# A change to a kernel

A Trainium2 kernel in Tile for eight cores. Each change is traced through the code before it is run; then its result is given, and at the end why.

## The inputs

From the reference program:

~~~python
D_MODEL = 2048
BATCH = 1
SEQ = 256
DEPTH = 1
N_META = 16
HEAD_DIM = 64
RWKV_HEADS = 16
RWKV_WIDTH = RWKV_HEADS * HEAD_DIM
FOX_HEADS = 16
FOX_WIDTH = FOX_HEADS * HEAD_DIM
DECAY_LORA = 96
AAA_LORA = 96
GATE_LORA = 256
D_FF = -(-8 * D_MODEL // (3 * 256)) * 256
Q_BLOCK = 128
RMS_EPS = 1e-6
GN_EPS = 64e-5
ATTN_SCALE = HEAD_DIM ** -0.5
RWKV_SPLITS = (RWKV_WIDTH, 2 * RWKV_WIDTH, 3 * RWKV_WIDTH,
               3 * RWKV_WIDTH + DECAY_LORA, 3 * RWKV_WIDTH + DECAY_LORA + AAA_LORA)
RWKV_COLS = 3 * RWKV_WIDTH + DECAY_LORA + AAA_LORA + GATE_LORA
FOX_SPLITS = (FOX_WIDTH, 2 * FOX_WIDTH, 3 * FOX_WIDTH)
FOX_COLS = 3 * FOX_WIDTH + FOX_HEADS
N_IN = RWKV_COLS + FOX_COLS + 2 * D_MODEL
kernel_name = 'hybrid_rwkv7_fox_meta_gated_block'
F32 = jnp.float32
_drawn_inputs = setup_float32
def setup_float32(seed: int = 0) -> dict:
    key = jax.random.key(0)
    ks = jax.random.split(key, 24)
    nrm = lambda k, shape, scale: jax.random.normal(k, shape, F32) * scale
    Dp = DEPTH
    return {
        'x': nrm(ks[0], (BATCH, SEQ, D_MODEL), 1.0),
        'meta_tokens': nrm(ks[1], (N_META, D_MODEL), 1.0),
        'norm1_g': 1.0 + nrm(ks[2], (Dp, D_MODEL), 0.05),
        'w_in': nrm(ks[3], (Dp, D_MODEL, N_IN), D_MODEL ** -0.5),
        'rwkv_mu': jax.random.uniform(ks[4], (Dp, RWKV_COLS), F32, 0.0, 1.0),
        'rwkv_w0': jax.random.uniform(ks[5], (Dp, RWKV_WIDTH), F32, -5.0, -1.0),
        'rwkv_w2': nrm(ks[6], (Dp, DECAY_LORA, RWKV_WIDTH), 0.5 * DECAY_LORA ** -0.5),
        'rwkv_a0': nrm(ks[7], (Dp, RWKV_WIDTH), 0.1),
        'rwkv_a2': nrm(ks[8], (Dp, AAA_LORA, RWKV_WIDTH), 0.5 * AAA_LORA ** -0.5),
        'rwkv_g2': nrm(ks[9], (Dp, GATE_LORA, RWKV_WIDTH), GATE_LORA ** -0.5),
        'rwkv_k_k': 0.85 + nrm(ks[10], (Dp, RWKV_WIDTH), 0.05),
        'rwkv_k_a': 1.0 + nrm(ks[11], (Dp, RWKV_WIDTH), 0.05),
        'rwkv_r_k': nrm(ks[12], (Dp, RWKV_HEADS, HEAD_DIM), 0.1),
        'rwkv_gn_w': 1.0 + nrm(ks[13], (Dp, RWKV_WIDTH), 0.05),
        'rwkv_gn_b': nrm(ks[14], (Dp, RWKV_WIDTH), 0.01),
        'fox_q_norm_g': 1.0 + nrm(ks[15], (Dp, HEAD_DIM), 0.05),
        'fox_k_norm_g': 1.0 + nrm(ks[16], (Dp, HEAD_DIM), 0.05),
        'fox_f_bias': jax.random.uniform(ks[17], (Dp, FOX_HEADS), F32, 1.0, 4.0),
        'w_branch_a': nrm(ks[18], (Dp, RWKV_WIDTH, D_MODEL), RWKV_WIDTH ** -0.5),
        'w_branch_b': nrm(ks[19], (Dp, FOX_WIDTH, D_MODEL), FOX_WIDTH ** -0.5),
        'w_o': nrm(ks[20], (Dp, D_MODEL, D_MODEL), D_MODEL ** -0.5),
        'norm2_g': 1.0 + nrm(ks[21], (Dp, D_MODEL), 0.05),
        'w_gate_up': nrm(ks[22], (Dp, D_MODEL, 2 * D_FF), D_MODEL ** -0.5),
        'w_down': nrm(ks[23], (Dp, D_FF, D_MODEL), D_FF ** -0.5),
    }
def setup_float32(seed=0):
    import zlib
    import numpy as np
    out = dict(_drawn_inputs(seed))
    spreads = {}
    factors = {'rwkv_w2': 6.449,
     'rwkv_a0': 4.238,
     'rwkv_k_k': 21.54,
     'rwkv_k_a': 3.464,
     'rwkv_gn_w': 3.502,
     'rwkv_gn_b': 28.693,
     'fox_q_norm_g': 7.979,
     'fox_k_norm_g': 5.95}
    for name, (base, spread) in spreads.items():
        noise = np.random.default_rng([zlib.crc32(name.encode()), seed]).standard_normal(out[name].shape)
        drawn = base * np.exp(spread * noise) if base else spread * noise
        out[name] = __import__('jax').numpy.asarray(drawn.astype(out[name].dtype))
    for name, factor in factors.items():
        out[name] = (out[name] * factor).astype(out[name].dtype)
    return out
def setup_inputs():
    return {k: jnp.asarray(v).astype(jnp.bfloat16) for k, v in setup_float32(0).items()}
~~~

## The kernel

This version passes the check below. Parts that the changes do not touch are left out, as marked.

~~~python
import ml_dtypes
import numpy as np
import concourse.bass as bass
from concourse import mybir
BF = mybir.dt.bfloat16
HF = mybir.dt.float16
F32 = mybir.dt.float32
ACT = mybir.ActivationFunctionType
ALU = mybir.AluOpType
AX = mybir.AxisListType
GROUPS = [list(range(8))]
ALL = ("core_a", "core_b", "hbm")
D = 2048
L = 272
KD = 16
DFF = 5632
FH = 704
C_R, C_K, C_V, C_LORA = 0, 1024, 2048, 3072
C_FQ, C_FK, C_FV, C_F, C_G = 3520, 4544, 5568, 6592, 6608
EXPC = float(np.exp(-0.5)) * 0.5
SEG = [(0, 16, 0), (16, 128, 17), (144, 128, 146)]
def input_shard_spec():
    return {
        "rwkv_w0": (None, ALL), "rwkv_w2": (None, None, ALL), "rwkv_a0": (None, ALL),
        "rwkv_a2": (None, None, ALL), "rwkv_g2": (None, None, ALL), "rwkv_k_k": (None, ALL),
        "rwkv_k_a": (None, ALL), "rwkv_r_k": (None, ALL, None), "rwkv_gn_w": (None, ALL),
        "rwkv_gn_b": (None, ALL), "w_branch_a": (None, None, ALL), "w_branch_b": (None, None, ALL),
        "w_o": (None, None, ALL), "norm2_g": (None, ALL), "w_down": (None, None, ALL),
        "x": (None, ALL, None),
    }
# ... lines 31 to 45 left out
def kernel(tc, ins, outs):
    nc = tc.nc
    pid = nc.partition_id()
# ... lines 49 to 57 left out
    with ExitStack() as es:
# ... lines 59 to 64 left out
        def T(name, shape, dt=BF):
            return sb.tile(shape, dt, name=name)
        TP = T
        def PZ(shape=(128, 272), dt=F32):
            return psz.tile(list(shape), dt, name="z")
        def PW(shape=(128, 512), dt=F32):
            return psw.tile(list(shape), dt, name="w")
        def PM(shape=(128, 512), dt=F32):
            return psm.tile(list(shape), dt, name="m")
        def PT(shape=(128, 512), dt=F32):
            return pst.tile(list(shape), dt, name="t")
        mm = nc.tensor.matmul
        V, A, G = nc.vector, nc.scalar, nc.gpsimd
        LNEXP, TANH = "natural_log_exp_and_others", "exp_and_others"
# ... lines 79 to 81 left out
        def nosync(i, before):
            tc.add_manual_dep(i.ins, before.ins.name, mybir.DependencyInfo(
                mybir.DependencyClass.NoSync, mybir.DependencyReason.DATA), reason="table order")
        def rsqrt(out, in_, scale=1.0, eps=None, behind=None):
            n = in_.shape[0]
            if eps is None:
                ln = A.activation(out, in_, ACT.Ln, scale=scale)
            else:
                ln = A.activation(out, in_, ACT.Ln, scale=scale, bias=epst[0:n, eps:eps + 1])
            if behind is not None:
                nosync(ln, behind)
            return A.activation(out, out, ACT.Exp, scale=-0.5)
        e2 = tc.sbuf_pool(name="e2", bufs=1)
        e2_ = e2.__enter__()
        def T2(name, shape, dt=BF):
            return e2_.tile(shape, dt, name=name)
# ... lines 98 to 102 left out
        def T(name, shape, dt=BF):
            return wp_.tile(shape, dt, name=name)
        def after(dma, trig):
            tc.add_manual_dep(dma.ins, trig.ins.name, mybir.DependencyInfo(
                mybir.DependencyClass.Sync, mybir.DependencyReason.SCHED_ONLY), reason="send first")
# ... lines 108 to 110 left out
        def warm(n):
            p = PM((128, 256))
            for i in range(n):
                mm(p[:], ident, cb[:, 0:256], start=True, stop=True)
# ... lines 115 to 124 left out
        def wload(name, c0, n, k0=0, k1=KD):
            t = wt[name]
            d = nc.sync.dma_start(out=t[:, k0:k1, :], in_=win[0, :, bass.ds(c0, n)].rearrange("(k p) m -> p k m", p=128)[:, k0:k1, :])
            return t, d
# ... lines 129 to 140 left out
        def vload(j, n):
            t, r = (vecB, j - 3) if j < 7 else (vec, j - 7)
            nc.sync.dma_start(out=t[r:r + 1, :], in_=ins[n][0:1, :])
# ... lines 144 to 172 left out
        def gather(out, in_, pattern="R p f -> S p R f"):
            s = next(sems)
            inc = cc.remote_dma_broadcast_einops(out, in_, remote_sem=s, repeat=pattern)
            t = cc.last_trigger
            cc.wait_inc(s, inc, acquire=[out])
            return t
# ... lines 179 to 232 left out
        def proj(w, c0, m, t0=0, t1=L):
            p = PZ((m, t1 - t0))
            for k in range(KD):
                mm(p[:], w[:, k, c0:c0 + m], xT[:, k, t0:t1], start=(k == 0), stop=(k == KD - 1))
            return p
        def shifted(name, w, c0, m, j, out=None, p=None, dve=False):
# ... lines 239 to 244 left out
            o_ = t if out is None else out
            fin_i = V.scalar_tensor_tensor(o_[:, 1:L], p[:, 0:L - 1], svA[0:m, j:j + 1], t[:, 1:L], ALU.mult, ALU.add)
            if out is not None:
                G.tensor_copy(out[:, 0:1], t[:, 0:1])
# ... lines 249 to 252 left out
        for k in range(KD):
            mm(plf[:], w_lora[:, k, :], xT[:, k, :], start=(k == 0), stop=(k == KD - 1))
            if k == 9:
# ... lines 256 to 259 left out
                om = T("om", [128, 4], F32)
                om_i = V.tensor_scalar(om[:], svA[:], -1.0, 1.0, ALU.mult, ALU.add)
        zl_i = shifted("zl", w_lora, 0, 64, 3, zlb, plf)
        gather(loA[:], zlb[:])
        fs = slice(64, 80)
        fraw, fa = T("fraw", [128, L], F32), T("fa", [128, L], F32)
        fmin = fraw
        V.tensor_copy(fraw[fs, :], plf[64:80, :])
        w_r, d = wload("w_r", pid * 128 + C_R, 128, 12, KD)
        after(d, zl_i)
        w_v, d = wload("w_v", pid * 128 + C_V, 128)
        nc.sync.dma_start(out=vec[5:6, 0:64], in_=ins["fox_q_norm_g"][0:1, :])
        nc.sync.dma_start(out=vec[6:7, 0:64], in_=ins["fox_k_norm_g"][0:1, :])
# ... lines 273 to 275 left out
        vload(8, "rwkv_gn_b")
        w_fq, _ = wload("w_fq", pid * 128 + C_FQ, 128)
        xr = TP("xr", [32, 8, 256])
        nc.sync.dma_start(out=xr[:], in_=ins["x"][0, :, :].rearrange("t (r c) -> t r c", r=8))
        w_fk, _ = wload("w_fk", pid * 128 + C_FK, 128)
        nc.sync.dma_start(out=g2[:], in_=ins["rwkv_g2"][0].rearrange("(r p) m -> p r m", p=128))
        w_fv, _ = wload("w_fv", pid * 128 + C_FV, 128)
        selt = TP("selt", [128, 2, 128])
        nc.sync.dma_start(out=selt[:], in_=seltab[bass.ds(pid, 1), :, :].rearrange("a p (h q) -> (a p) h q", h=2))
        w_ga, _ = wload("w_ga", pid * 256 + C_G, 256)
        w_gb, _ = wload("w_gb", pid * 256 + C_G + 2048, 256)
        wb = TP("wb", [128, 8, 256])
        nc.sync.dma_start(out=wb[:], in_=ins["w_branch_b"][0].rearrange("(k p) m -> p k m", p=128))
# ... lines 289 to 297 left out
        V.tensor_copy(sv[:, 14:15], pvB[:, 4:5])
        hv = T("hv", [128, 16], F32)
        V.tensor_scalar(hv[:, 3:7], sv[:, 3:7], 0.5, None, ALU.mult)
        V.tensor_scalar(hv[:, 7:8], sv[:, 5:6], -1.0, None, ALU.mult)
        zk = shifted("zk", w_k, 0, 128, 1, p=pk)
        def S(j, p0=0, p1=128):
            return sv[p0:p1, j:j + 1]
        omka = T("omka", [128, 1], F32)
        V.tensor_scalar(omka[:], S(6), -0.5, 1.0, ALU.mult, ALU.add)
        sq = T("sq", [128, L])
        A.activation(sq[:], zk[:], ACT.Square, scale=S(5))
        tw, tg = T("tw", [64, 2, L]), g1x[:].rearrange("p (a k) t -> p a (k t)", a=2)
        A.activation(tw[:], loA[:, 0:2, :], ACT.Tanh)
        pr = PZ((128, L))
        rn = T("rn", [128, L], F32)
        for k in range(KD):
            mm(pr[:], w_r[:, k, :], xT[:, k, :], start=(k == 0), stop=(k == KD - 1))
            if k == 11:
                pn = PW((128, L))
                mm(pn[:], bd1, sq[:], start=True, stop=True)
                V.tensor_scalar(rn[:], pn[:], 1e-24, None, ALU.max)
                pu = PW((128, L))
                for i in range(2):
# ... lines 321 to 324 left out
        sd = T("sd", [128, L], F32)
        A.activation(sd[:], pu[:], ACT.Tanh, scale=0.5, bias=hv[:, 3:4])
        sa = T("sa", [128, L], F32)
        A.activation(sa[:], pa[:], ACT.Tanh, scale=0.5, bias=hv[:, 4:5])
        pre6 = A.preload_act_table_set(LNEXP)
        A.activation(rn[:], rn[:], ACT.Ln)
        V.tensor_scalar(dd[:, 1:17], sd[:, 0:16], 1.0, None, ALU.add)
        V.tensor_scalar(dd[:, 17:275].rearrange("p (c t) -> p c t", c=2)[:, :, 1:129],
                        sd[:, 16:272].rearrange("p (c t) -> p c t", c=2), 1.0, None, ALU.add)
        cum = T("cum", [128, 275], F32)
        V.tensor_tensor_scan(cum[:], rstm[:], dd[:], 0.0, ALU.mult, ALU.add)
        ag = T("ag", [128, L], F32)
        V.tensor_scalar(ag[:], sa[:], 0.5, 0.5, ALU.mult, ALU.add)
        c3 = cum[:, 17:275].rearrange("p (c t) -> p c t", c=2)
        cumr = T("cumr", [128, 275], F32)
        G.tensor_copy(cumr[:, 0:17], cum[:, 0:17])
        V.tensor_tensor(cumr[:, 17:275].rearrange("p (c t) -> p c t", c=2), c3,
                        c3[:, :, 64:65].to_broadcast([128, 2, 129]), ALU.subtract)
        G.tensor_tensor(ag[:], zk[:], ag[:], ALU.mult)
        zr = shifted("zr", w_r, 0, 128, 0, p=pr, dve=True)
        fac = T("fac", [128, L], F32)
        V.tensor_scalar(fac[:], sa[:], hv[:, 6:7], omka[:], ALU.mult, ALU.add)
        Ep, Em = T("Ep", [128, 275], F32), T("Em", [128, 275], F32)
        A.activation(Ep[:], cumr[:], ACT.Exp, scale=-EXPC)
        A.activation(rn[:], rn[:], ACT.Exp, scale=-0.5)
        em_i = A.activation(Em[:], cumr[:], ACT.Exp, scale=EXPC)
        def E3(e, off):
            return e[:, 17:275].rearrange("p (c t) -> p c t", c=2)[:, :, off:off + 128]
        def X3(x, p=slice(0, 128)):
            return x[p, 16:272].rearrange("p (c t) -> p c t", c=2)
        arc, arm = T("arc", [128, 2, 2, 128]), T("arm", [128, 16])
        bt, kt = T("bt", [128, 272]), T("kt", [128, 272])
        kf, kb, zE, zEm = T("kf", [128, L], F32), sa, sd[:, 0:256].rearrange("p (c t) -> p c t", c=2), T("zEm", [128, 16], F32)
        G.tensor_tensor(arc[:, :, 1, :], X3(zr), E3(Ep, 1), ALU.mult)
        V.scalar_tensor_tensor(zE, X3(zk), hv[:, 7:8], E3(Ep, 0), ALU.mult, ALU.mult)
        for c, c0 in ((0, 0), (1, 144)):
            c1 = 144 + 128 * c
            V.scalar_tensor_tensor(kb[:, c0:c1], ag[:, c0:c1], S(5), rn[:, c0:c1], ALU.mult, ALU.mult)
            V.tensor_tensor(arc[:, c, 0, :], zE[:, c, :], rn[:, c1 - 128:c1], ALU.mult)
            bt_i = V.tensor_tensor(bt[:, c1 - 128:c1], kb[:, c1 - 128:c1], E3(Em, 1)[:, c, :], ALU.mult)
        warm(3)
        zv = T("zv", [128, L], F32)
        zvb = T("zvb", [128, L])
        G.tensor_tensor(kf[:], zk[:], fac[:], ALU.mult)
        G.tensor_tensor(X3(kt), X3(kf), E3(Em, 1), ALU.mult)
        btm, ktm = T("btm", [128, 16]), T("ktm", [128, 16])
        G.tensor_tensor(btm[:], kb[:, 0:16], Em[:, 1:17], ALU.mult)
        G.tensor_tensor(ktm[:], kf[:, 0:16], Em[:, 1:17], ALU.mult)
        V.scalar_tensor_tensor(zEm[:], zk[:, 0:16], hv[:, 7:8], Ep[:, 0:16], ALU.mult, ALU.mult)
        arm_i = V.tensor_tensor(arm[:], zEm[:], rn[:, 0:16], ALU.mult)
        gq = T("gq", [128, 1], F32)
        front.__exit__(None, None, None)
        s_ = next(sems)
        inc = cc.remote_dma_broadcast_einops(xoc[:], xr[:], remote_sem=s_, rearrange="R P S F -> S P R F")
        cc.wait_inc(s_, inc, acquire=[xoc[:]])
        qT = T("qT", [128, 256])
        ybt = TP("ybt", [128, 256])
        gz = T("gz", [128, 3, 256], F32)
        th = TP("thg", [128, 4, 256])
        fvt = [None] * 3
        marks = {'gz': [], 'em': em_i}
        def filler():
            def piece(w, c0, t0=0, t1=L):
                p = PZ((128, t1 - t0))
                for k in range(KD):
                    mm(p[:], w[:, k, c0:c0 + 128], xT[:, k, t0:t1], start=(k == 0), stop=(k == KD - 1))
                    yield p
            def squares(p):
                n = p.shape[1]
                s = wk.tile([128, L], BF, name="fsq")
                A.activation(s[:, 0:n], p[:], ACT.Square)
                c = wk.tile([128, L], F32, name="fpc")
                V.tensor_copy(c[:, 0:n], p[:])
                return s[:, 0:n], c
            def rstd(s):
                n = s.shape[1]
                pm = PZ((128, n))
                mm(pm[:], bdm, s, start=True, stop=True)
                r = wk.tile([128, L], F32, name="frs")
                marks["ln"] = rsqrt(r[:, 0:n], pm[:], 1.0, 0, pre6)
                return r
            def values():
                for p in piece(w_fv, 0):
                    yield
                fT = T("fT", [128, L])
                A.activation(fT[:], p[:], ACT.Copy)
                yield "stop"
                pt = PZ((128, 3, 128), BF)
                for c, (s, t, o) in enumerate(SEG):
                    nc.tensor.transpose(pt[0:t, c, :], fT[:, s:s + t], ident)
                fvt[0], f12 = T("fvt0", [16, 128]), T("fvt12", [128, 2, 128])
                A.activation(f12[:], pt[:, 1:3, :], ACT.Copy)
                A.activation(fvt[0][:], pt[0:16, 0, :], ACT.Copy)
                fvt[1], fvt[2] = f12[:, 0, :], f12[:, 1, :]
                yield
            for p in piece(w_v, 0):
                yield
            tv = zv
            nosync(A.activation(tv[:], p[:], ACT.Copy, scale=om[:, 2:3]), em_i)
            nosync(V.scalar_tensor_tensor(zv[:, 1:L], p[:, 0:L - 1], svA[:, 2:3], tv[:, 1:L], ALU.mult, ALU.add), bt_i)
            G.tensor_copy(zvb[:], zv[:])
            yield "stop"
# ... lines 427 to 441 left out
            for h in range(2):
                ph = slice(64 * h, 64 * h + 64)
                V.scalar_tensor_tensor(kpd[ph, h, :], ck[ph, :], S(13, 64 * h, 64 * h + 64), r[ph, :], ALU.mult, ALU.mult)
            yield from fv_
            fb = sv[64:80, 14:15]
            nosync(A.activation(fa[fs, :], fraw[fs, :], ACT.Abs, bias=fb), marks["late"])
            nosync(G.tensor_scalar(fmin[fs, :], fraw[fs, :], fb, 0.0, ALU.add, ALU.min), marks["late"])
            A.activation(fa[fs, :], fa[fs, :], ACT.Exp, scale=-1.0)
            A.activation(fa[fs, :], fa[fs, :], ACT.Ln, bias=1.0)
            G.tensor_tensor(fmin[fs, :], fmin[fs, :], fa[fs, :], ALU.subtract)
            cc_ = fa
            V.tensor_tensor_scan(cc_[fs, :], rstm[fs, 1:2].to_broadcast([16, L]), fmin[fs, :], 0.0, ALU.mult, ALU.add)
            G.tensor_copy(chl[fs, :], cc_[fs, :])
            G.tensor_tensor(chl[96:112, :], cc_[fs, :], chl[fs, :], ALU.subtract)
            def gate(i, b=None):
                w = (w_ga, w_gb)[i // 2]
                ts = slice(0, 256) if b is None else slice(128 * b, 128 * b + 128)
                for p in piece(w, 128 * (i % 2), 16 + ts.start, 16 + ts.stop):
                    yield
                if "tanh" in marks:
                    tc.keep_in_program_order(A.activation(th[:, i, ts], p[:], ACT.Tanh, scale=0.5))
                else:
                    (V.tensor_copy if i % 2 else A.copy)(gz[:, i, ts], p[:])
                    marks["gz"].append((i, ts))
            pe = {}
            def scores(h, b):
                nk = 144 + 128 * b
                p = (PM if b else PT)((128, L))
                mm(p[:, 0:nk], qT[:, 128 * b:128 * b + 128], kpd[:, h, 0:nk], start=True, stop=False)
                mm(p[:, 0:nk], selt[:, h, :], chl[:, 0:nk], start=False, stop=False)
                mm(p[:, nk - 128:nk], ident, neg, start=False, stop=True)
                nmx, sm = T(f"nmx{h}{b}", [128, 1], F32), T(f"sm{h}{b}", [128, 1], F32)
                V.tensor_reduce(nmx[:], p[:, 0:nk], AX.X, ALU.max, negate=True)
                pe[h, b] = T(f"pe{h}{b}", [128, L])
                A.activation(pe[h, b][:, 0:nk], p[:, 0:nk], ACT.Exp, bias=nmx[:], accum_out=sm[:])
                V.reciprocal(sm[:], sm[:])
                V.tensor_scalar(pe[h, b][:, 0:nk], pe[h, b][:, 0:nk], sm[:], None, ALU.mult)
            def mix(h):
                PTc0, PTc1, PTm = T(f"PTc0{h}", [128, 256]), T(f"PTc1{h}", [128, 128]), T(f"PTm{h}", [16, 256])
                pT = (PM if h else PT)((128, 640), BF)
                for b in range(2):
                    pn_ = pe[h, b]
# ... lines 484 to 487 left out
                if h:
                    A.activation(PTc0[:], pT[:, 0:256], ACT.Copy)
                    A.activation(PTc1[:], pT[:, 256:384], ACT.Copy)
                    A.activation(PTm[:], pT[0:16, 384:640], ACT.Copy)
                else:
                    V.tensor_copy(PTc0[:], pT[:, 0:256])
                    V.tensor_copy(PTc1[:], pT[:, 256:384])
                    V.tensor_copy(PTm[:], pT[0:16, 384:640])
                return PTc0, PTc1, PTm
            def apply(po, h, PTc0, PTc1, PTm):
                ph = slice(64 * h, 64 * h + 64)
                mm(po[ph, :], fvt[1][:, ph], PTc0[:], start=True, stop=False)
                mm(po[ph, 128:256], fvt[2][:, ph], PTc1[:], start=False, stop=False)
                mm(po[ph, :], fvt[0][:, ph], PTm[:], start=False, stop=True)
            def some(g, n):
                for _ in range(n):
                    if next(g, 1) == 1:
                        return
                    yield
# ... lines 507 to 527 left out
            apply(po, 1, *mx1)
            marks["yb"] = A.activation(ybt[:], po[:], ACT.Copy)
            marks["fox"] = True
            yield
            yield from gate(3, 0)
            yield "g3"
            yield from gate(2, 1)
            yield from gate(3, 1)
        fill_ = filler()
        def F(n):
            for _ in range(n):
                u = next(fill_, None)
                if isinstance(u, str):
                    return u
        def late_vectors():
            pv = PT((128, 7), BF)
            nc.tensor.transpose(pv[:], vec[:], ident[0:7, 0:7])
            A.activation(sv[:, 7:14], pv[:], ACT.Copy)
            nosync(V.tensor_copy(sv[64:128, 12:14], sv[0:64, 12:14]), marks["late"])
            V.tensor_scalar(gq[:], S(12), 0.125, None, ALU.mult)
        R3 = [None, None]
        KMs, RBTs = [T("KM0", [128, 2, 2, 128]), T("KM1", [128, 2, 2, 128])], [T("RB0", [128, 2, 128]), T("RB1", [128, 2, 128])]
        vt, btk, ktk = [None] * 3, [None] * 3, [None] * 3
        def bcm(m):
            return m.rearrange("p (a f) -> p a f", a=1).to_broadcast([128, 2, 128])
        def half(c):
            H = (0, 1)
            def HT(n, shape=(128, 2, 128), dt=HF):
                return T(f"{n}_{c}", list(shape), dt)
            sl = slice(16 + 128 * c, 144 + 128 * c)
            pH = [PW((128, 3, 128)) for h in H]
            A1, A1T, NN, X1T = HT("A1"), HT("A1T"), HT("NN"), HT("X1T")
            rb = HT("rb", dt=BF)
            for h in H:
                ph = slice(64 * h, 64 * h + 64)
                mm(pH[h][:, 0:2, :].rearrange("p a t -> p (a t)"), bt[ph, sl], arc[ph, c, :, :].rearrange("p a t -> p (a t)"),
                   start=True, stop=True)
                mm(pH[h][:, 2, :], arc[ph, c, 0, :], bt[ph, sl], start=True, stop=True)
            for h in H:
                V.tensor_tensor(A1T[:, h, :], pH[h][:, 0, :], up_d, ALU.mult)
                V.tensor_tensor(A1[:, h, :], pH[h][:, 2, :], lo_d, ALU.mult)
                A.activation(rb[:, h, :], pH[h][:, 1, :], ACT.Copy)
            for h in H:
                marks["late"] = V.tensor_tensor(NN[:, h, :], pH[h][:, 2, :], lo_n, ALU.mult)
            if c == 0:
                late_vectors()
            yield
            p = PW((128, 2, 2, 128))
            for h in H:
                mm(p[:, 0, h, :], A1T[:, h, :], A1[:, h, :], start=True, stop=True)
                mm(p[:, 1, h, :], A1[:, h, :], A1T[:, h, :], start=True, stop=True)
            V.tensor_tensor(X1T[:], A1T[:], bcm(idh[:]), ALU.add)
            G.tensor_tensor(RBTs[c][:], rb[:], bcm(up_i), ALU.mult)
            AA2 = HT("AA2", (128, 2, 2, 128))
            A.activation(AA2[:], p[:], ACT.Copy)
            def km(h):
                pK = PW((128, 2, 128))
                ph = slice(64 * h, 64 * h + 64)
                mm(pK[:].rearrange("p a t -> p (a t)"), kt[ph, sl], arc[ph, c, :, :].rearrange("p a t -> p (a t)"),
                   start=True, stop=True)
                V.tensor_tensor(KMs[c][:, h, :, :], pK[:], cb[:, 7 * 128:9 * 128].rearrange("p (m t) -> p m t", m=2), ALU.mult)
            km(0)
            yield
            p = PW((128, 2, 2, 128))
            for h in H:
                mm(p[:, 0, h, :], AA2[:, 1, h, :], AA2[:, 0, h, :], start=True, stop=True)
                mm(p[:, 1, h, :], AA2[:, 0, h, :], AA2[:, 1, h, :], start=True, stop=True)
            AA4 = HT("AA4", (128, 2, 2, 128))
            A.activation(AA4[:], p[:], ACT.Copy)
            def xstep(name, lhs, rhs, dt=HF, add=True):
                px = PW((128, 2, 128))
                for h in H:
                    mm(px[:, h, :], lhs[:, h, :], rhs[:, h, :], start=True, stop=True)
                o = HT(name, dt=dt)
                if add:
                    V.tensor_tensor(o[:], px[:], rhs[:], ALU.add)
                else:
                    V.tensor_copy(o[:], px[:])
                return o
            X2T = xstep("X2T", AA2[:, 0], X1T)
            km(1)
            RHS = HT("RHS", dt=BF)
            def tok_v():
                pt = PT((128, 2, 128), BF)
                nc.tensor.transpose(pt[:, 0, :], zvb[:, sl], ident)
                nc.tensor.transpose(pt[:, 1, :], arc[:, c, 0, :], ident)
                vt[c + 1] = T(f"vt{c + 1}", [128, 128])
                A.activation(vt[c + 1][:], pt[:, 0, :], ACT.Copy)
                A.activation(RHS[:, :, 0:64], pt[:, 1, :].rearrange("p (h d) -> p h d", h=2), ACT.Copy)
            def tok_k():
                pt = PT((128, 2, 128), BF)
                nc.tensor.transpose(pt[:, 0, :], bt[:, sl], ident)
                nc.tensor.transpose(pt[:, 1, :], kt[:, sl], ident)
                bk = T(f"bk{c}", [128, 2, 128])
                A.activation(bk[:], pt[:], ACT.Copy)
                btk[c + 1], ktk[c + 1] = bk[:, 0, :], bk[:, 1, :]
            if c == 0:
# ... lines 625 to 629 left out
            A8 = HT("A8")
            A.activation(A8[:], p[:], ACT.Copy)
            X3T = xstep("X3T", AA4[:, 0], X2T)
            if c == 1:
# ... lines 634 to 637 left out
            for h in H:
                mm(pR[:, h, :], KMs[c][:, h, 0, :], vt[c + 1][:, 64 * h:64 * h + 64], start=True, stop=True)
            A.activation(RHS[:, :, 64:128], pR[:], ACT.Copy)
            yield
            p = PW((128, 2, 2, 128))
            for h in H:
                mm(p[:, 0, h, :], X4T[:, h, :], NN[:, h, :], start=True, stop=True)
                mm(p[:, 1, h, :], NN[:, h, :], X4T[:, h, :], start=True, stop=True)
            MM = HT("MM", (128, 2, 2, 128))
            A.activation(MM[:], p[:], ACT.Copy)
            R = xstep("R0", X4T, RHS, BF, False)
            if c == 0:
# ... lines 650 to 655 left out
            M2 = HT("M2", (128, 2, 2, 128))
            A.activation(M2[:], p[:], ACT.Copy)
            R = xstep("R1", MM[:, 1], R, BF)
            if c == 1:
# ... lines 660 to 664 left out
            M4T = HT("M4T")
            A.activation(M4T[:], p[:], ACT.Copy)
            R = xstep("R2", M2[:, 1], R, BF)
            yield
# ... lines 669 to 671 left out
        def meta():
            H = (0, 1)
            A1T, A1, XT = [T("m" + n, [16, 2, 16], HF) for n in ("A1T", "A1", "X1T")]
            AKT, RHS = T("mAKT", [16, 2, 16]), T("mRHS", [16, 2, 64])
            def b16(m):
                return m[0:16, 0:16].rearrange("p (a f) -> p a f", a=1).to_broadcast([16, 2, 16])
            for h in H:
                p = (PT if h else PM)((16, 3, 16))
                ph = slice(64 * h, 64 * h + 64)
                mm(p[:, 0, :], btm[ph, :], arm[ph, :], start=True, stop=True)
                mm(p[:, 1, :], arm[ph, :], btm[ph, :], start=True, stop=True)
                mm(p[:, 2, :], ktm[ph, :], arm[ph, :], start=True, stop=True)
                V.tensor_tensor(A1T[:, h, :], p[:, 0, :], up_s[0:16, 0:16], ALU.mult)
                V.tensor_tensor(A1[:, h, :], p[:, 1, :], lo_d[0:16, 0:16], ALU.mult)
                V.tensor_tensor(AKT[:, h, :], p[:, 2, :], up_s[0:16, 0:16], ALU.mult)
            V.tensor_tensor(XT[:], A1T[:], b16(idh[:]), ALU.add)
            yield
            m3 = T("m3", [16, 3, 128])
            pt = PT((16, 3, 128), BF)
            for i, src in enumerate((zvb, btm, ktm)):
                nc.tensor.transpose(pt[:, i, :], src[:, 0:16], ident)
            A.activation(m3[:], pt[:], ACT.Copy)
            vt[0], btk[0], ktk[0] = m3[:, 0, :], m3[:, 1, :], m3[:, 2, :]
            a, aT = A1, A1T
            for lev in range(3):
                p = PM((16, 2, 2, 16))
                for h in H:
                    mm(p[:, 0, h, :], aT[:, h, :], a[:, h, :], start=True, stop=True)
                    mm(p[:, 1, h, :], a[:, h, :], aT[:, h, :], start=True, stop=True)
                n = T(f"mAA{lev}", [16, 2, 2, 16], HF)
                V.tensor_copy(n[:], p[:])
                a, aT = n[:, 0], n[:, 1]
                yield
                p = PM((16, 2, 16))
                for h in H:
                    mm(p[:, h, :], a[:, h, :], XT[:, h, :], start=True, stop=True)
                n = T(f"mX{lev}", [16, 2, 16], HF)
                V.tensor_tensor(n[:], p[:], XT[:], ALU.add)
                XT = n
                if lev == 1:
                    pR = PW((16, 2, 64))
                    for h in H:
                        mm(pR[:, h, :], AKT[:, h, :], vt[0][:, 64 * h:64 * h + 64], start=True, stop=True)
                    A.activation(RHS[:], pR[:], ACT.Copy)
                yield
            p = PM((16, 2, 64))
            for h in H:
                mm(p[:, h, :], XT[:, h, :], RHS[:, h, :], start=True, stop=True)
            A.activation(Rm[:], p[:], ACT.Copy)
            yield
        def terms():
            rk = T("rk", [128, 256])
            G.tensor_tensor(rk[:], zr[:, 16:], kf[:, 16:], ALU.mult)
            G.tensor_scalar(rk[:], rk[:], S(9), None, ALU.mult)
            pgs = T("pgs", [128, 256], F32)
            bon = T("bon", [128, 256], F32)
            pgw = T("pgw", [128, 256], F32)
            out_terms.extend([bon, pgw])
            yield
            for i in range(2):
                tc.keep_in_program_order(A.activation(tg[64 * i:64 * i + 64, :, :], loA[:, 3 + i:7:2, 16:], ACT.Exp, scale=-1.0))
                yield
            A.activation(tg, tg, ACT.Ln, bias=1.0)
            yield
            tgb = T("tgb", [128, 2, 256])
            A.activation(tgb[:], tg, ACT.Exp, scale=-1.0)
            yield
            pg = PT((128, 256))
            for i in range(2):
                mm(pg[:], g2[:, i, :], tgb[:, i, :], start=(i == 0), stop=(i == 1))
            A.activation(pgs[:], pg[:], ACT.Copy)
            yield
            pb = PT((128, 256))
            mm(pb[:], bd1, rk[:], start=True, stop=True)
            A.activation(bon[:], pb[:], ACT.Copy)
            G.tensor_tensor(bon[:], bon[:], zv[:, 16:], ALU.mult)
            G.tensor_scalar(bon[:], bon[:], S(8), None, ALU.add)
            G.tensor_tensor(bon[:], bon[:], pgs[:], ALU.mult)
            G.tensor_scalar(pgw[:], pgs[:], S(7), None, ALU.mult)
        out_terms = []
        F(17)
        gens = [half(0), half(1), meta(), terms()]
        fills = [4, 4, 0, 0]
        while gens:
            keep = []
            for g, n in zip(gens, fills):
                if next(g, 1) is None:
                    F(n)
                    keep.append((g, n))
            gens, fills = [k[0] for k in keep], [k[1] for k in keep]
        bon, pgw = out_terms
        PH = [slice(0, 64), slice(64, 128)]
        esc = T("esc", [128, 2], F32)
        nosync(V.tensor_tensor(esc[:, 0:1], Ep[:, 16:17], Em[:, 17:18], ALU.mult), marks["late"])
        nosync(V.tensor_tensor(esc[:, 1:2], Ep[:, 145:146], Em[:, 146:147], ALU.mult), marks["late"])
        id2 = TP("id2", [32, 32])
        V.tensor_scalar(id2[:], ident[0:32, 0:32], 2.0, None, ALU.mult)
        S0 = [T("S00", [128, 64]), T("S01", [128, 64])]
        ya = TP("ya", [128, 256])
        GT = T("GT", [128, 64])
        Q = T("Q", [128, 2, 128])
        def qmix(c):
            pQ = PW((128, 128))
            for h, ph in enumerate(PH):
                mm(pQ[ph, :], R3[c][:, h, 0:64], RBTs[c][:, h, :], start=True, stop=True)
            V.tensor_tensor(Q[:, c, :], pQ[:], arc[:, c, 1, :], ALU.add)
        def outs_(c):
            cs = slice(128 * c, 128 * c + 128)
            pY = PW((128, 128))
            for h, ph in enumerate(PH):
                mm(pY[ph, :], R3[c][:, h, 64:128], RBTs[c][:, h, :], start=True, stop=False)
# ... lines 783 to 798 left out
            rgn = T(f"rgn{c}", [128, 128], F32)
            marks["rgn"] = rsqrt(rgn[:], pvv[:], 1.0, 1)
            V.tensor_tensor(cpg[:], cpg[:], rgn[:], ALU.mult)
            marks["ya"] = V.tensor_tensor(ya[:, cs], cpg[:], bon[:, cs], ALU.add)
            yield
        pG = PW((128, 64))
        for h, ph in enumerate(PH):
            mm(pG[ph, :], R3[0][:, h, 0:64], btk[1][:, ph], start=True, stop=True)
        for h, ph in enumerate(PH):
            V.tensor_tensor(GT[ph, :], pG[ph, :], ident[ph, ph], ALU.add)
        pS = PW((128, 64))
        for h, ph in enumerate(PH):
# ... lines 811 to 819 left out
        for h, ph in enumerate(PH):
# ... lines 821 to 833 left out
        next(y1)
        rgn_i, ya_i = marks["rgn"], marks["ya"]
        gather(yaA[:], ya[:])
        while "fox" not in marks:
            F(1)
        yb_i = marks["yb"]
        gather(ybA[:], ybt[:])
        pre = tc.keep_in_program_order(A.preload_act_table_set(TANH))
        nosync(pre, rgn_i)
        nosync(pre, marks["ln"])
        marks["tanh"] = True
        for i, ts in marks["gz"]:
            tc.keep_in_program_order(A.activation(th[:, i, ts], gz[:, i, ts], ACT.Tanh, scale=0.5))
        while F(1) != "g3":
            pass
        wp.__exit__(None, None, None)
        e2.__exit__(None, None, None)
        lp = es.enter_context(tc.sbuf_pool(name="late", bufs=1, reuse_waits="tile"))
        def TL(name, shape, dt=BF):
            return lp.tile(shape, dt, name=name)
        T = TL
        wg = [TL(f"wg{i}", [128, 4, 640]) for i in range(4)]
        wgu6 = TL("wgu6", [128, KD, 128])
        hdA = [TL(f"hdA{i}", [128, 8, 256]) for i in range(5)] + [TL("hdA5", [128, 8, 256])]
        fin0 = TL("fin0", [128, 8, 256])
        wu = [TL(f"wu{i}", [128, 4, 640]) for i in range(4)]
        wd = TL("wd", [128, 5, 8, 256])
        wd6 = TL("wd6", [128, 4, 256])
        fin = [fin0, TL("fin1", [128, 8, 256])]
        gu = ins["w_gate_up"][0].rearrange("(k p) m -> p k m", p=128)
        dn = ins["w_down"][0].rearrange("(r q) m -> q r m", q=FH)
        late = []
        for w, off in ((wg, 0), (wu, DFF)):
            for i in range(4):
                late.append((w[i][:], gu[:, 4 * i:4 * i + 4, bass.ds(pid * FH + off, 640)]))
        late.append((wgu6[:, :, 0:64], gu[:, :, bass.ds(pid * FH + 640, 64)]))
        late.append((wgu6[:, :, 64:128], gu[:, :, bass.ds(pid * FH + DFF + 640, 64)]))
        for i in range(5):
            late.append((wd[:, i, :, :], dn[128 * i:128 * i + 128]))
        for i in range(2):
            late.append((wd6[64 * i:64 * i + 64], dn[640:704, i::2, :]))
        late = iter(late)
        hist = []
        def flow(n, trig=None):
            for _ in range(n):
                o_, i_ = next(late)
                d = nc.sync.dma_start(out=o_, in_=i_)
                if trig is not None:
                    after(d, trig)
                    trig = None
                if len(hist) >= 2:
                    after(d, hist[-2])
                hist.append(d)
        flow(6)
        flow(2, yb_i)
        mg, h2n = [[T(f"{n}{b}", [128, 2, 128]) for b in range(2)] for n in ("mg", "h2n")]
        h2 = T("h2", [128, 2, 256], F32)
        sq2 = T("sq2", [128, 2, 256])
        TB = [slice(0, 128), slice(128, 256)]
        tt_ = {}
        def branch(i, b):
            w, y = ((wa, yaA), (wb, ybA))[i // 2]
            p = PW((128, 2, 128))
            for m in range(2):
                for k in range(8):
                    mm(p[:, m, :], w[:, k, 128 * m:128 * m + 128], y[:, k, TB[b]], start=(k == 0), stop=(k == 7))
            tt_[i, b] = T(f"t{i}{b}", [128, 2, 128], F32)
            V.scalar_tensor_tensor(tt_[i, b][:], th[:, i:i + 2, TB[b]], 1.0, p[:], ALU.add, ALU.mult)
        def merge(b):
            V.tensor_tensor(mg[b][:], tt_[0, b][:], tt_[2, b][:], ALU.add)
            gather(mgA[b], mg[b][:].rearrange("p m t -> p (m t)"))
        es.enter_context(tc.manual_schedule(engines={mybir.EngineType.DVE}))
        g2h = T("g2h", [128, 2], F32)
        V.tensor_scalar(g2h[:], sv[:, 10:12], 0.5, None, ALU.mult)
        idf = T("idf", [128, 128], F32)
        V.tensor_copy(idf[:], ident)
        branch(0, 0)
        branch(0, 1)
        branch(2, 0)
        merge(0)
        F(100)
        branch(2, 1)
        merge(1)
        po = []
        for b in range(2):
            p = PW((128, 2, 128))
            po.append(p)
            for m in range(2):
                for r in range(4):
                    mm(p[:, m, 32 * r:32 * r + 32], xoc[:, 4 * b + r, 128 * m:128 * m + 128], id2[:], start=(m == 0 and r == 0), stop=False)
        warm(3)
        for b, ts in enumerate(TB):
            p = po[b]
            g_ = mgA[b].rearrange("p r (m t) -> p r m t", m=2)
            for m in range(2):
                for k in range(KD):
                    mm(p[:, m, :], wo[:, k, 128 * m:128 * m + 128], g_[:, k // 2, k % 2, :], start=False, stop=(m == 1 and k == KD - 1))
            h2_i = V.tensor_tensor(h2n[b][:], p[:], g2h[:].rearrange("p (m o) -> p m o", o=1).to_broadcast([128, 2, 128]), ALU.mult)
            gather(h2A[:, b], h2n[b][:].rearrange("p m t -> p (m t)"))
            A.activation(sq2[:, :, ts], p[:], ACT.Square, scale=0.5)
            A.activation(h2[:, :, ts], p[:], ACT.Copy, scale=0.5)
        pss = PT((1, 256))
        pht = PM((128, 2, 256))
        def sumsq(b):
            for m in range(2):
                mm(pss[:, TB[b]], ones[:, 0:1], sq2[:, m, TB[b]], start=(m == 0), stop=(m == 1))
        def residual(b):
            for m in range(2):
                nc.tensor.transpose(pht[:, b, 128 * m:128 * m + 128], h2[:, m, TB[b]], idf[:])
        flow(9, h2_i)
        h2t = T("h2t", [128, 2, 256], F32)
        residual(0)
        sumsq(0)
        hb = h2A[:].rearrange("p b r (m t) -> p r m b t", m=2)
        def ffn_mm(p, w, c0, b):
            for k in range(KD):
                wk_ = w[k // 4][:, k % 4, c0:c0 + 128] if w is not wgu6 else w[:, k, c0:c0 + 128]
                o_, i_ = (p[:].rearrange("p (b t) -> p b t", b=2), hb[:, k // 2, k % 2]) if b is None else (p[:, TB[b]], hb[:, k // 2, k % 2, b])
                mm(o_, wk_, i_, start=(k == 0), stop=(k == KD - 1))
        def act_hidden(hd, pgt, pup, m, u0):
            g = wk.tile([128, 256], F32, name="gg")
            u = wk.tile([128, 256], F32, name="uu")
            t = wk.tile([128, 256], F32, name="tt")
            V.tensor_tensor(g[0:m, :], pgt, rst2[0:m, :], ALU.mult)
            A.activation(t[0:m, :], g[0:m, :], ACT.Tanh, scale=0.5)
            V.tensor_tensor(u[0:m, :], pup, rst2[u0:u0 + m, :], ALU.mult)
            V.scalar_tensor_tensor(t[0:m, :], t[0:m, :], 1.0, g[0:m, :], ALU.add, ALU.mult)
            V.tensor_tensor(hd, t[0:m, :], u[0:m, :], ALU.mult)
        hd = [T(f"hd{i}", [128 if i < 5 else 64, 256]) for i in range(6)]
        first = [(PZ((128, 256)), PW((128, 256))) for i in range(2)]
        for j in range(2):
            for i in range(2):
                ffn_mm(first[i][0], wg, 128 * i, j)
                ffn_mm(first[i][1], wu, 128 * i, j)
                if j == 0 and i == 0:
                    sumsq(1)
                    ssl = T("ssl", [1, 256], F32)
                    A.activation(ssl[:], pss[:], ACT.Copy)
                    gather(ssA[:], ssl[:], "R p f -> S (R p) f")
                if j == 1 and i == 0:
# ... lines 974 to 983 left out
        residual(1)
        A.activation(h2t[:], pht[:], ACT.Copy)
        col.__exit__(None, None, None)
        cc = es.enter_context(tc.collective(replica_groups=GROUPS, shared_outs=[t[:] for t in hdA[0:5] + fin] + [hdA[5][0:64]], sems=8))
        sems = iter(cc.sems)
        for i in range(6):
            if i < 2:
                pgt, pup = first[i]
            elif i < 5:
                pgt, pup = PZ((128, 256)), PW((128, 256))
                for w, p in ((wg, pgt), (wu, pup)):
                    ffn_mm(p, w, 128 * i, None)
            else:
                p = PZ((128, 256))
                ffn_mm(p, wgu6, 0, None)
            if i < 5:
                act_hidden(hd[i][:], pgt[:], pup[:], 128, 0)
            else:
                act_hidden(hd[i][:], p[0:64, :], p[64:128, :], 64, 64)
            gather(hdA[i][:] if i < 5 else hdA[i][0:64], hd[i][:])
        nc.scalar.dma_start(out=hdA[5][64:128, 0:8:2, :], in_=hdA[5][0:64, 1:8:2, :])
        def down(po, b, lo, hi):
            for i in range(lo, hi):
                for r in range(8 if i < 5 else 4):
                    w, h = (wd[:, i, r, :], hdA[i][:, r]) if i < 5 else (wd6[:, r, :], hdA[i][:, 2 * r])
                    mm(po[:], h[:, TB[b]], w, start=(i == 0 and r == 0), stop=(i == 5 and r == 3))
        po = [PW((128, 256)) for b in range(2)]
# ... lines 1011 to 1014 left out
        for q in range(2):
            ob = T(f"ob{q}", [128, 256])
            V.scalar_tensor_tensor(ob[:], po[q][:], 0.5, h2t[:, q, :], ALU.mult, ALU.add)
            gather(fin[q][:], ob[:])
            nc.scalar.dma_start(out=outs[0][0, 128 * q:128 * q + 128, :].rearrange("p (r c) -> p r c", r=8), in_=fin[q][:])
~~~

## The check

Each version is built for the chip and then run in the instruction-level simulator with its race detector on. The run must end, and the outputs must be finite and agree with the reference within bounds. A version can fail by a data race, a semaphore race, a deadlock, NaN or inf, wrong values, a read of memory that it has not written, or a refusal by the build. The simulator fills memory that was never written with NaN and refuses most reads of bytes that still belong to an earlier tile. Tile gives a tile its slot at its first write; tiles of one tag take their slots in the order in which the code first writes them, while other ready work may be reordered; a deadlock over slots is found when the kernel is built.

## Change 1, to the kernel above

~~~diff
--- before.py
+++ after.py
@@ -370,8 +370,6 @@
         btm, ktm = T("btm", [128, 16]), T("ktm", [128, 16])
         G.tensor_tensor(btm[:], kb[:, 0:16], Em[:, 1:17], ALU.mult)
         G.tensor_tensor(ktm[:], kf[:, 0:16], Em[:, 1:17], ALU.mult)
-        V.scalar_tensor_tensor(zEm[:], zk[:, 0:16], hv[:, 7:8], Ep[:, 0:16], ALU.mult, ALU.mult)
-        arm_i = V.tensor_tensor(arm[:], zEm[:], rn[:, 0:16], ALU.mult)
         gq = T("gq", [128, 1], F32)
         front.__exit__(None, None, None)
         s_ = next(sems)
@@ -555,20 +553,23 @@
             def HT(n, shape=(128, 2, 128), dt=HF):
                 return T(f"{n}_{c}", list(shape), dt)
             sl = slice(16 + 128 * c, 144 + 128 * c)
-            pH = [PW((128, 3, 128)) for h in H]
+            pX, pN = PW((128, 2, 2, 128)), PW((128, 2, 128))
             A1, A1T, NN, X1T = HT("A1"), HT("A1T"), HT("NN"), HT("X1T")
             rb = HT("rb", dt=BF)
             for h in H:
                 ph = slice(64 * h, 64 * h + 64)
-                mm(pH[h][:, 0:2, :].rearrange("p a t -> p (a t)"), bt[ph, sl], arc[ph, c, :, :].rearrange("p a t -> p (a t)"),
+                mm(pX[:, h, :, :].rearrange("p a t -> p (a t)"), bt[ph, sl], arc[ph, c, :, :].rearrange("p a t -> p (a t)"),
                    start=True, stop=True)
-                mm(pH[h][:, 2, :], arc[ph, c, 0, :], bt[ph, sl], start=True, stop=True)
             for h in H:
-                V.tensor_tensor(A1T[:, h, :], pH[h][:, 0, :], up_d, ALU.mult)
-                V.tensor_tensor(A1[:, h, :], pH[h][:, 2, :], lo_d, ALU.mult)
-                A.activation(rb[:, h, :], pH[h][:, 1, :], ACT.Copy)
-            for h in H:
-                marks["late"] = V.tensor_tensor(NN[:, h, :], pH[h][:, 2, :], lo_n, ALU.mult)
+                ph = slice(64 * h, 64 * h + 64)
+                mm(pN[:, h, :], arc[ph, c, 0, :], bt[ph, sl], start=True, stop=True)
+            V.tensor_tensor(A1T[:], pX[:, :, 0, :], bcm(up_d), ALU.mult)
+            V.tensor_tensor(A1[:], pN[:], bcm(lo_d), ALU.mult)
+            A.activation(rb[:], pX[:, :, 1, :], ACT.Copy)
+            marks["late"] = V.tensor_tensor(NN[:], pN[:], bcm(lo_n), ALU.mult)
+            if c == 0:
+                nosync(V.scalar_tensor_tensor(zEm[:], zk[:, 0:16], hv[:, 7:8], Ep[:, 0:16], ALU.mult, ALU.mult), marks["late"])
+                nosync(V.tensor_tensor(arm[:], zEm[:], rn[:, 0:16], ALU.mult), marks["late"])
             if c == 0:
                 late_vectors()
             yield
@@ -749,7 +750,7 @@
             G.tensor_tensor(bon[:], bon[:], pgs[:], ALU.mult)
             G.tensor_scalar(pgw[:], pgs[:], S(7), None, ALU.mult)
         out_terms = []
-        F(17)
+        F(16)
         gens = [half(0), half(1), meta(), terms()]
         fills = [4, 4, 0, 0]
         while gens:
@@ -865,7 +866,8 @@
         late = []
         for w, off in ((wg, 0), (wu, DFF)):
             for i in range(4):
-                late.append((w[i][:], gu[:, 4 * i:4 * i + 4, bass.ds(pid * FH + off, 640)]))
+                for a, b in ([(0, 4)] if off == 0 or i < 3 else [(0, 2), (2, 4)]):
+                    late.append((w[i][:, a:b], gu[:, 4 * i + a:4 * i + b, bass.ds(pid * FH + off, 640)]))
         late.append((wgu6[:, :, 0:64], gu[:, :, bass.ds(pid * FH + 640, 64)]))
         late.append((wgu6[:, :, 64:128], gu[:, :, bass.ds(pid * FH + DFF + 640, 64)]))
         for i in range(5):
@@ -884,7 +886,7 @@
                 if len(hist) >= 2:
                     after(d, hist[-2])
                 hist.append(d)
-        flow(6)
+        flow(5)
         flow(2, yb_i)
         mg, h2n = [[T(f"{n}{b}", [128, 2, 128]) for b in range(2)] for n in ("mg", "h2n")]
         h2 = T("h2", [128, 2, 256], F32)
@@ -900,7 +902,9 @@
             tt_[i, b] = T(f"t{i}{b}", [128, 2, 128], F32)
             V.scalar_tensor_tensor(tt_[i, b][:], th[:, i:i + 2, TB[b]], 1.0, p[:], ALU.add, ALU.mult)
         def merge(b):
-            V.tensor_tensor(mg[b][:], tt_[0, b][:], tt_[2, b][:], ALU.add)
+            mg_i = V.tensor_tensor(mg[b][:], tt_[0, b][:], tt_[2, b][:], ALU.add)
+            if b:
+                flow(1, mg_i)
             gather(mgA[b], mg[b][:].rearrange("p m t -> p (m t)"))
         es.enter_context(tc.manual_schedule(engines={mybir.EngineType.DVE}))
         g2h = T("g2h", [128, 2], F32)
@@ -929,6 +933,8 @@
                 for k in range(KD):
                     mm(p[:, m, :], wo[:, k, 128 * m:128 * m + 128], g_[:, k // 2, k % 2, :], start=False, stop=(m == 1 and k == KD - 1))
             h2_i = V.tensor_tensor(h2n[b][:], p[:], g2h[:].rearrange("p (m o) -> p m o", o=1).to_broadcast([128, 2, 128]), ALU.mult)
+            if b == 0:
+                flow(1, h2_i)
             gather(h2A[:, b], h2n[b][:].rearrange("p m t -> p (m t)"))
             A.activation(sq2[:, :, ts], p[:], ACT.Square, scale=0.5)
             A.activation(h2[:, :, ts], p[:], ACT.Copy, scale=0.5)
~~~

### Trace

1. The diff in order.
 - Front: the two DVE instructions that write `zEm` and `arm` leave their place before `front.__exit__`; the name `arm_i` goes.
 - `half`, PSUM: `pH`, two `PW((128, 3, 128))` tiles, one per head, becomes `pX` (128, 2, 2, 128) and `pN` (128, 2, 128), both heads in each.
 - `half`, readers: per-head `A1T`, `A1`, `rb`, `NN` become one instruction each over both heads; `zEm` and `arm` come in for c == 0 behind `marks["late"]`.
 - `F(17)` becomes `F(16)`.
 - `late`: `wu[3]` is loaded in two pieces; `flow(6)` becomes `flow(5)`; `merge(1)` and the first h2 pass each get a `flow(1, ...)`.

2. Moved `zEm`/`arm`: does anyone read `arm` before its new write? The printed reader is `meta()`, in `mm(p[:, 0, :], btm[ph, :], arm[ph, :], ...)`. `gens = [half(0), half(1), meta(), terms()]` steps `half(0)` first, and the new writes precede its first yield. Thus `arm` is written ahead of `meta`'s first trip in program order, and Tile's tracking orders DVE before PE. The inputs: `rn`, `hv` and `Ep` come from `T`, rebound to `wp_`, whose exit is much later; `Ep` is also read afterwards for `esc`. The output tile of `shifted` is allocated in left-out lines, but `terms` reads its sibling `zr` after `front.__exit__`. `marks["late"]` is the `NN` instruction, which needs only `pN` and `lo_n`, so the NoSync edges cannot form a circle through `arm`. Any use of `arm_i` in left-out lines is not guessed at.

3. Space and shape of the new PSUM tiles. `pX` is 2·2·128·4 = 2048 bytes per partition, exactly one bank; `pN` is 1024 bytes. Two `PW` slots are taken, as before, and the tag already holds 2048-byte tiles such as `p = PW((128, 2, 2, 128))`. Head 0 writes columns 0..255 of `pX`, head 1 columns 256..511; neither crosses a bank. The `has_written` question: head 1's `start=True` clears the bits of the whole bank, including those under head 0. Both groups are single matmuls with `start=True, stop=True`, and clearing bits leaves data alone, so no partial sum is lost by that route.

4. Engine legality of the merged readers. `V.tensor_tensor(A1T[:], pX[:, :, 0, :], bcm(up_d), ALU.mult)` has one PSUM input, one broadcast SBUF input and an SBUF output, all of shape (128, 2, 128). `bcm` is applied the same way to `up_i` on a mask. The ScalarE read of `pX[:, :, 1, :]` and the DVE read of `pX[:, :, 0, :]` share a bank, and Tile serializes two different engines on one bank. These hold.

5. Now the matmuls themselves, for c = 0. Trip h = 0: `ph = slice(0, 64)`, so `bt[0:64, 16:144]` is stationary and `arc[0:64, 0]` moving. The contraction is 64 rows starting at partition 0: the row tile at 0, row groups 0 and 1. The output is `pX[:, 0]`, 128 partitions, bank X. Trip h = 1: `bt[64:128, 16:144]` and `arc[64:128, 0]`, row tile at 64, row groups 2 and 3. The output is `pX[:, 1]`, again 128 partitions, again bank X. The two follow each other with nothing between them. The same pair occurs on `pN`: `arc[0:64, 0, 0, :]` into `pN[:, 0]`, then `arc[64:128, 0, 0, :]` into `pN[:, 1]`. Does anything keep the two writes apart in time?

6. The Trainium skill's TensorE page states that matmuls in distinct row groups run concurrently in the array, with starts about 4 ns apart. Each of these streams 256 columns, at least about 107 ns, so the two overlap for nearly their whole length. Start and end in program order does not prevent that. The PSUM page states that different row tiles may not access one bank at the same time, that software must synchronize them, and that such a pair of one tiling mode in one bank × quadrant raises PSUM_COLLISION. Disjoint columns do not help, since the collision is by bank × quadrant, and here all four quadrants are shared.

7. Could Tile insert a wait? Two TensorE instructions in one bank get queue order only, and across row tiles of one tiling mode that is not enough; the Tile page says to give each row tile its own PSUM tile. The removed line `pH = [PW((128, 3, 128)) for h in H]` gave exactly that. So do `pK = PW((128, 2, 128))` inside `km(h)` and `p = (PT if h else PM)((16, 3, 16))` in `meta`. The printed matmuls between `pX[:, 0]` and `pX[:, 1]`: none. No semaphore wait by another engine's result separates them either, as all operands (`bt`, `arc`) are ready together. The pair is therefore unordered on one bank, on `pX` and again on `pN`, in both halves.

8. Other shared tiles, for contrast. The `p[:, 0, h, :]` products of `half` use `A1T[:, h, :]`, a contraction over all 128 partitions: one full row tile. `pQ[ph, :]` contracts over 128 rows and splits heads by output partitions, hence by quadrant. Neither has the pattern of step 5.

9. `F(16)`. The first piece yields 16 times; the seventeenth step wrote `zv` and `zvb` and yielded `"stop"`. Now `F(4)` after `half(0)`'s first trip performs that step and returns on the string. `zvb` is next read in `tok_v` and in `meta`'s second trip, both later; `zv` in `terms` later still. The `PZ` tile stays full slightly longer, and the printed part of `half` takes only `PW` and `PT`, so no slot waits on itself there.

10. Weight flow. Entries: 4 for `wg`, 3 + 2 for `wu`, 2 for `wgu6`, 5 for `wd`, 2 for `wd6`: 18. Calls: 5 + 2 + 1 + 1 + 9 = 18. The slices `[:, 0:2]` and `[:, 2:4]` with `gu` rows 12..13 and 14..15 cover `wu[3]`. Its two pieces wait on `mg_i` and on the first `h2_i`, neither of which needs `wu`; the iterator is exhausted exactly.

11. Weighing. The moved `arm`, the filler count and the split load close. The sharing of `pX` and `pN` by row tiles 0 and 64 does not: it occurs in the first trip of `half(0)`, on adjacent matmuls, irrespective of the rest of the schedule. The forecast is a PSUM bank conflict between unordered TensorE writes, reported as a data race, first on `pX`.

Verdict before the run: it fails with a data race (chance of passing: 6 in 100).

### Result

The version failed with a data race.

~~~text
concourse.bass_interp.WorkerRaceCondition: Worker process crashed during simulation: 1 (exit code 1), 2 (exit code 1), 4 (exit code 1), 5 (exit code 1), 6 (exit code 1), 7 (exit code 1), 8 (exit code 1)
Worker 1 raised bass_rust.PsumBankConflict: PSUM bank conflict (core 0): PE WRITE(w_468) and the earlier PE WRITE(w_468) both use PSUM bank 3, partitions 0-31, and nothing orders them: the earlier instruction is PE instruction #202 and engine PE is only synchronized with PE instructions through #162. PSUM collision: two Tensor Engine matmuls from different row tiles (stationary operands at SBUF partitions 0 and 64, tiling mode 64x128) write the same PSUM bank quadrant (partitions 0-127 and 0-127) without ordering. The PE array runs different row tiles of one tiling mode concurrently; on trn2 t [cut]
Prior Instruction I-475 :  PE Matmult wait:S[Pool_88]>=12 out=[dt.float32@w_468_set:[[512, 128], [1, 256]]] in=[dt.bfloat16@arc_412_set:[[512, 64], [1, 256]], dt.bfloat16@bt_414_set+16:[[272, 64], [1, 128]]] start_tensor_calc=True stop_tensor_calc=True tile_size=(64, 128) tile_position=(0, 0) ldweights=False  layer=timed_kernel
Current Instruction I-476 :  PE Matmult out=[dt.float32@w_468_set+256:[[512, 128], [1, 256]]] in=[dt.bfloat16@arc_412_set+32768:[[512, 64], [1, 256]], dt.bfloat16@bt_414_set+17424:[[272, 64], [1, 128]]] start_tensor_calc=True stop_tensor_calc=True tile_size=(64, 128) tile_position=(64, 0) ldweights=False  update:S[PE_88]+=2 layer=timed_kernel
Prior Instruction Traceback:
File "kernel.py", line 759, in kernel
if next(g, 1) is None:
File "kernel.py", line 561, in half
mm(pX[:, h, :, :].rearrange("p a t -> p (a t)"), bt[ph, sl], arc[ph, c, :, :].rearrange("p a t -> p (a t)"),
~~~

## Trying a fix

Steps 5 to 7 found it: I-475 and I-476 are the pX matmuls for h = 0 and 1, offsets 0 and 256 of w_468, row tiles 0 and 64, bank 3, unordered. pN repeats it. Each head needs its own PSUM tile, so the readers must split. The message is cut after "on trn2 t".

~~~diff
--- before.py
+++ after.py
@@ -554,18 +554,18 @@
                 return T(f"{n}_{c}", list(shape), dt)
             sl = slice(16 + 128 * c, 144 + 128 * c)
-            pX, pN = PW((128, 2, 2, 128)), PW((128, 2, 128))
+            pH = [PW((128, 3, 128)) for h in H]
             A1, A1T, NN, X1T = HT("A1"), HT("A1T"), HT("NN"), HT("X1T")
             rb = HT("rb", dt=BF)
             for h in H:
                 ph = slice(64 * h, 64 * h + 64)
-                mm(pX[:, h, :, :].rearrange("p a t -> p (a t)"), bt[ph, sl], arc[ph, c, :, :].rearrange("p a t -> p (a t)"),
+                mm(pH[h][:, 0:2, :].rearrange("p a t -> p (a t)"), bt[ph, sl], arc[ph, c, :, :].rearrange("p a t -> p (a t)"),
                    start=True, stop=True)
-            for h in H:
-                ph = slice(64 * h, 64 * h + 64)
-                mm(pN[:, h, :], arc[ph, c, 0, :], bt[ph, sl], start=True, stop=True)
-            V.tensor_tensor(A1T[:], pX[:, :, 0, :], bcm(up_d), ALU.mult)
-            V.tensor_tensor(A1[:], pN[:], bcm(lo_d), ALU.mult)
-            A.activation(rb[:], pX[:, :, 1, :], ACT.Copy)
-            marks["late"] = V.tensor_tensor(NN[:], pN[:], bcm(lo_n), ALU.mult)
+                mm(pH[h][:, 2, :], arc[ph, c, 0, :], bt[ph, sl], start=True, stop=True)
+            for h in H:
+                V.tensor_tensor(A1T[:, h, :], pH[h][:, 0, :], up_d, ALU.mult)
+                V.tensor_tensor(A1[:, h, :], pH[h][:, 2, :], lo_d, ALU.mult)
+                A.activation(rb[:, h, :], pH[h][:, 1, :], ACT.Copy)
+            for h in H:
+                marks["late"] = V.tensor_tensor(NN[:, h, :], pH[h][:, 2, :], lo_n, ALU.mult)
             if c == 0:
                 nosync(V.scalar_tensor_tensor(zEm[:], zk[:, 0:16], hv[:, 7:8], Ep[:, 0:16], ALU.mult, ALU.mult), marks["late"])
~~~

Each bank now receives one row tile: 0 in pH[0], 64 in pH[1], 1536 bytes in each of two PW slots as in the passing kernel. The moved zEm and arm still follow the last NN and precede meta. F(16), the split wu[3] load and the 18 queued loads stay. The crash came before those parts had run to their end, so a hidden fault in the filler order or load flow is the remaining risk, judged small. Chance of passing: 88 in 100.

The patched version passed the check.

The pass confirms that one PSUM tile per head removes the conflict. The patch cures the fault; it was not run on a chip. It gives up the readers merged over both heads and keeps the change's other parts, none of which was tested alone. No other printed place needs mending. "Each head needs its own PSUM tile, so the readers must split" is too strong: zero-padded operands contracted over 128 partitions would allow a shared bank.

## Why change 1 failed

The PSUM page has the deciding rule: different row tiles of one tiling mode may not write one bank × quadrant unordered. Before the change, `pH` gave each head its own tile, hence its own bank.

The rule is the chip's as well: the PSUM page measured error 1004 for such pairs at four or more fp32 columns, and here there are more. This kernel on a chip: not run.

The trace in hindsight. The forecast was right, and by the true cause; step 5, with the rules in steps 6 and 7, decided it.

Step 6 is too wide in "Each of these streams 256 columns". That holds for `pX`; the `pN` matmuls move `bt[ph, sl]`, 128 columns, about 53 ns at 2.4 GHz against 107.

The counts of steps 3, 9 and 10 recompute: 2048 and 1024 bytes, 16 yields before `"stop"`, 18 entries for the 18 that the five `flow` calls take. The patched version keeps the moved `arm`, `F(16)` and the split load, and its pass settles those doubts together for the simulator. Step 2 left `shifted` and any unseen `arm_i` use open; the same pass closes both.

To carry over. When a change packs per-head matmuls into one PSUM tile, check the operands' start partitions: if the heads sit in different row tiles of one tiling mode and their outputs share a bank and quadrant, disjoint columns and queue order do not make the writes safe.
